# A change to a kernel

A Trainium2 kernel in raw Bass. Each change is traced through the code before it is run; then its result is given, and at the end why.

## The inputs

From the reference program:

~~~python
D_MODEL = 1024
BATCH = 1
SEQ = 256
DEPTH = 1
A_HEADS = 8
A_HEAD_DIM = 64
IDX_HEADS = 8
IDX_DIM = 32
TOPK_MAX = 256
Q_BLOCK = 128
REL_BUCKETS = 32
REL_MAX_DIST = 128
B_HEADS = 4
B_KEY_DIM = 128
B_VAL_DIM = 128
CHUNK = 64
N_EXPERTS = 32
TOP_K = 4
D_FF = 1024
SWIGLU_LIMIT = 7.0
SWIGLU_ALPHA = 1.702
EXPERT_BLOCK = 256
EPS = 1e-6
A_WIDTH = A_HEADS * A_HEAD_DIM
B_WIDTH = B_HEADS * B_VAL_DIM
IN_SPLITS = (A_WIDTH, A_WIDTH, A_WIDTH,
             IDX_HEADS * IDX_DIM, IDX_HEADS, IDX_DIM,
             B_HEADS * B_KEY_DIM, B_HEADS * B_KEY_DIM,
             B_WIDTH, B_WIDTH,
             D_MODEL, D_MODEL)
IN_WIDTH = sum(IN_SPLITS)
kernel_name = "hybrid_dsa_hgrn2_moe_block"
_drawn_inputs = setup_inputs
def setup_inputs(seed: int = 0) -> dict:
    key = jax.random.key(seed)
    ks = jax.random.split(key, 18)
    nrm = jax.random.normal
    f32 = jnp.float32
    return {
        "x": nrm(ks[0], (BATCH, SEQ, D_MODEL), f32),
        "w_in": nrm(ks[1], (DEPTH, D_MODEL, IN_WIDTH), f32) * D_MODEL ** -0.5,
        "w_up_a": nrm(ks[2], (DEPTH, A_WIDTH, D_MODEL), f32) * A_WIDTH ** -0.5,
        "w_up_b": nrm(ks[3], (DEPTH, B_WIDTH, D_MODEL), f32) * B_WIDTH ** -0.5,
        "w_out": nrm(ks[4], (DEPTH, D_MODEL, D_MODEL), f32) * D_MODEL ** -0.5,
        "norm_mix": 1.0 + 0.1 * nrm(ks[5], (DEPTH, D_MODEL), f32),
        "norm_ffn": 1.0 + 0.1 * nrm(ks[6], (DEPTH, D_MODEL), f32),
        "norm_final": 1.0 + 0.1 * nrm(ks[7], (D_MODEL,), f32),
        "hgrn_norm": 1.0 + 0.1 * nrm(ks[8], (DEPTH, B_HEADS, B_VAL_DIM), f32),
        "lb_logits": 0.5 * nrm(ks[9], (DEPTH + 1, B_HEADS * B_KEY_DIM), f32),
        "rel_bias": 0.5 * nrm(ks[10], (REL_BUCKETS, A_HEADS), f32),
        "w_router": nrm(ks[11], (DEPTH, D_MODEL, N_EXPERTS), f32) * D_MODEL ** -0.5,
        "b_router": 0.01 * nrm(ks[12], (DEPTH, N_EXPERTS), f32),
        "w_gu": nrm(ks[13], (DEPTH, N_EXPERTS, D_MODEL, 2 * D_FF), f32) * D_MODEL ** -0.5,
        "b_gu": 0.01 * nrm(ks[14], (DEPTH, N_EXPERTS, 2 * D_FF), f32),
        "w_down": nrm(ks[15], (DEPTH, N_EXPERTS, D_FF, D_MODEL), f32) * D_FF ** -0.5,
        "b_down": 0.01 * nrm(ks[16], (DEPTH, N_EXPERTS, D_MODEL), f32),
    }
def setup_inputs(seed=0):
    import zlib
    import numpy as np
    out = dict(_drawn_inputs(seed))
    spreads = {}
    factors = {'b_gu': 8.0, 'b_down': 8.0}
    for name, (base, spread) in spreads.items():
        noise = np.random.default_rng([zlib.crc32(name.encode()), seed]).standard_normal(out[name].shape)
        drawn = base * np.exp(spread * noise) if base else spread * noise
        out[name] = __import__('jax').numpy.asarray(drawn.astype(out[name].dtype))
    for name, factor in factors.items():
        out[name] = (out[name] * factor).astype(out[name].dtype)
    return out
~~~

## The kernel

This version passes the check below. Parts that the changes do not touch are left out, as marked.

~~~python
import math
from contextlib import ExitStack
import numpy as np
import concourse.bass as bass
from concourse import mybir
F32 = mybir.dt.float32
F32R = mybir.dt.float32r
I32 = mybir.dt.int32
U32 = mybir.dt.uint32
ALU = mybir.AluOpType
ACT = mybir.ActivationFunctionType
AX = mybir.AxisListType
P = 128
D, S = 1024, 256
NT = S // P
NJ = D // P
AH, AD = 8, 64
# ... lines 18 to 20 left out
NE, TOP_K, FF = 32, 4, 1024
# ... lines 22 to 24 left out
SLOTS = 64
MAX_ITEMS = NE + S * TOP_K // SLOTS
TAB = 64
# ... lines 28 to 64 left out
def t5_bucket(dist):
    exact = BUCKETS // 2
    if dist < exact:
        return max(dist, 0)
    return min(exact + int(math.log(dist / exact) / math.log(MAX_DIST / exact) * (BUCKETS - exact)),
# ... lines 70 to 80 stand in the diff
        np.broadcast_to(np.arange(S + SLOTS), (P, S + SLOTS)), cols,
        i[:, None] % NE == np.arange(NE)[None, :]], axis=1).astype(np.float32)
    levels = np.zeros((P, LEVELS, P // 2), np.int32)
# ... lines 84 to 88 left out
    onehot = np.zeros((BUCKETS, PITCH + 1), np.float32)
# ... lines 90 to 92 left out
def build(nc, x, w_in, w_up_a, w_up_b, w_out, norm_mix, norm_ffn, norm_final, hgrn_norm, lb_logits,
          rel_bias, w_router, b_router, w_gu, b_gu, w_down, b_down, consts, levels, onehot, out):
    ctx = ExitStack()
    with ctx:
        def sb(name, words, dt=F32, parts=P):
            return ctx.enter_context(nc.sbuf_tensor(name, [parts, words], dt))
        def sem(name):
            return ctx.enter_context(nc.semaphore(name))
# ... lines 101 to 108 left out
        x_sb = sb("x_sb", NT * D)
        hT_region = sb("hT_region", NJ * S)
        hg = sb("hg", 4096)
        qk_silu = sb("qk_silu", CHUNK)
        idx_region = sb("idx_region", 1536)
        work = sb("work", NT * D)
        work0 = sb("work0", AH * P)
        va_region = sb("va_region", NT * 512)
# ... lines 117 to 125 stand in the diff
        bias_region, vb_region = bias_vb[:, 0:3072], bias_vb[:, 3072:CHUNK]
        homes = [ring[:, n, :] for n in range(SLOTS_IN_RING)] + [sig_ab[:, :], qk_silu[:, :], bias_vb[:, :], hg[:, :]]
        wr_sb = lvl[:, 0:NJ * NE].bitcast(F32)
        table = score[0:1, 0:2 * TAB + 1].bitcast(I32)
        psum = ctx.enter_context(nc.psum_tensor("psum", [P, 8, 512], F32))
        rel_rows = nc.dram_tensor("rel_rows", (AH, SHIFTS, PITCH + 1), F32)
        def banks(a, b):
# ... lines 133 to 141 stand in the diff
        hT_low = x_r[:, :].rearrange("p (j t) -> p j t", j=NJ)
        x_high, x_low, ident_r = x_r[:, :], work_r[:, :], idx_r[:, 1024:1024 + P]
        mergedT = hT_region[:, :].rearrange("p (j t) -> p j t", j=NJ)
        perm = work[:, :].rearrange("p (r j q) -> p r j q", r=NT, j=NJ)
        relu1 = work[:, :].rearrange("p (h s) -> p h s", h=AH)
        relu0 = work0[:, :].rearrange("p (h s) -> p h s", h=AH)
# ... lines 148 to 153 left out
        v_a = va_region[:, :].rearrange("p (r c) -> p r c", r=NT)
        iqT = idx_region[:, 0:512].rearrange("p (m t) -> p m t", m=2)
        ik4 = idx_region[:, 512:512 + S]
        score1, score0 = score[:, 0:S], score[:, S:S + P]
        wT = score[96:96 + IH, 0:S]
# ... lines 159 to 169 left out
        gate_sb, lin_sb, xgT_sb = (hT_region[:, i * 512:(i + 1) * 512] for i in range(3))
        act_sb, actT_sb = gate_sb, lin_sb
        sig_sb, y_sb = va_region[:, 512:1024], x_sb[:, 1536:2048]
        combT_sb, gatesT_sb = idx_region[:, 832:832 + NT * P], idx_region[:, 1152:1152 + NT * P]
        xg_sb, final_gain = va_region[:, 0:512], work0[:, 0:D]
        out_sb = hT_region[:, :].rearrange("p (r d) -> p r d", r=NT)
        pick = idx_region[:, 0:128].rearrange("p (r s) -> p r s", r=NT)
# ... lines 177 to 179 left out
        h2 = perm
        h2T = mergedT
        at = [0]
        def take(n):
            at[0] += n
            return tiny[:, at[0] - n:at[0]]
        g_mix, ss, rs, ms = take(NJ), take(NT), take(NT), take(2 * NT)
        lb0, lb1, lbm, lb, lb_rest = (take(BH) for _ in range(5))
        tiny_lb = tiny[:, at[0] - 5 * BH:at[0] - 3 * BH]
        g_hgrn = take(BH)
        w_idx = take(NT * IH).rearrange("p (r h) -> p r h", r=NT)
        top8 = take(8)
        row_max, den = {r: take(AH) for r in range(NT)}, {r: take(AH) for r in range(NT)}
        o_ss, o_rs = take(NT * BH), take(NT * BH)
        router_b = take(NE)
        r_logits = take(NT * NE).rearrange("p (r e) -> p r e", r=NT)
        r_top = take(NT * 8).rearrange("p (r k) -> p r k", r=NT)
        r_idx = take(NT * 8).rearrange("p (r k) -> p r k", r=NT)
        r_neg, r_den = take(NT), take(NT)
        r_gate = take(NT * TOP_K).rearrange("p (r k) -> p r k", r=NT)
        sel_pad = take((NT + 1) * NE)
# ... lines 201 to 209 stand in the diff
        x_in = [sem("x_in0"), sem("x_in1")]
        consts_in, gain_in, params_in, rel_in, cell_zero = (
# ... lines 212 to 221 left out
        down_used, router_w_in = sem("down_used"), sem("router_w_in")
        squares, rs_ready, pool_step = sem("squares"), sem("rs_ready"), sem("pool_step")
# ... lines 224 to 243 left out
                             "yb_mm", "yb_ready"))
        up_a_mm, up_a_ready = sem("up_a_mm"), sem("up_a_ready")
# ... lines 246 to 257 stand in the diff
            sem(n) for n in ("pick_ready", "comb_ready", "gate_ready", "act_ready"))
        sigm_ready, xg_ready, actT_ready, combT_ready, y_ready = (
            sem(n) for n in ("sigm_ready", "xg_ready", "actT_ready", "combT_ready", "y_ready"))
        gather_mm, actT_mm, combT_mm, y_mm, all_mm = (
            sem(n) for n in ("gather_mm", "actT_mm", "combT_mm", "y_mm", "all_mm"))
# ... lines 263 to 284 left out
        def _(sp):
            for r in range(NT):
                sp.dma_start(xr[:, r, :], x[0, r * P:(r + 1) * P, :]).then_inc(x_in[r], 16)
            for n in range(SPLIT):
                s = slot_of(n)
                if n == 1:
                    for dst, src in [
                        (tiny_lb, lb_logits), (g_hgrn, hgrn_norm), (lvl[:, :], levels),
                        (router_b, b_router.partition_broadcast(P).rearrange("p a e -> p (a e)")),
                    ]:
                        sp.dma_start(dst, src).then_inc(params_in, 16)
                if n == 2:
                    sp.wait_ge(rel_row_ready, 1)
                    sp.dma_start(rel_rows.ap(), rel_row.unsqueeze(1).broadcast_to([AH, SHIFTS, PITCH + 1])).then_inc(
                        rel_stored, 16)
                if n == RAW + 1:
                    sp.wait_ge(rel_stored, 16)
                    for r, dst in ((1, bias1), (0, bias0)):
                        keys = (r + 1) * P
                        for a in range(0, P, SHIFTS):
                            src = bass.AP(rel_rows, S - 1 - r * P - a,
# ... lines 306 to 357 left out
            sp.wait_ge(out_mm, 2 * NT)
# ... lines 359 to 375 left out
            sp.wait_ge(table_ready, 1)
# ... lines 377 to 388 left out
        def _(pe):
# ... lines 390 to 401 left out
            def keep_warm(n, bank):
                for _ in range(n):
                    mm(psum[:, bank, 0:P], ident, ident, start=True, stop=True, skip_group_check=True)
# ... lines 405 to 607 left out
            def up(n, m, y_high, y_low):
                high, low = split_parts(n, UP_FORM)
                dst = psum[:, m // 2, (m % 2) * S:(m % 2 + 1) * S]
                cols = slice(m * P, (m + 1) * P)
                tok = [slice(k * S, (k + 1) * S) for k in range(4)]
# ... lines 613 to 620 left out
            dst = banks(6, 8).rearrange("p (h t) -> p h t", h=BH)
            for h in range(BH):
                for r in range(NT):
                    last = nc.tensor.transpose(dst[:, h, r * P:(r + 1) * P], ob[:, r, h, :], ident)
# ... lines 625 to 649 left out
            for r, half in halves:
                cols = slice(r * D + half * 512, r * D + (half + 1) * 512)
                mm(psum[:, 4 + 2 * r + half, :], ident_r, x_high[:, cols], start=True, stop=False,
                   skip_group_check=True)
                last = mm(psum[:, 4 + 2 * r + half, :], ident_r, x_low[:, cols], start=False, stop=True,
                          skip_group_check=True)
            last.then_inc(y_mm, 1)
# ... lines 657 to 672 stand in the diff
            for r, half in halves:
                for m in range(NJ):
                    s = slot_of(len(ORDER) + 2 + m // 4)
# ... lines 676 to 684 left out
                        last.then_inc(w_used[s], 1)
                last.then_inc(out_mm, 1)
# ... lines 687 to 695 stand in the diff
            mm(psum[:, 1, 0:3 * NE], before, sel_pad, start=True, stop=False, skip_group_check=True)
            mm(psum[:, 1, NE:3 * NE], ones, sel[:, 0, :].unsqueeze(1).broadcast_to([P, 2, NE]), start=False, stop=False,
# ... lines 698 to 700 left out
            keep_warm(3, 3)
            def gather(r):
                for half in range(2):
                    last = mm(psum[half * 64:half * 64 + 64, 3, :], pick[:, r, :],
                              h2[:, r, 4 * half:4 * half + 4, :].rearrange("p j q -> p (j q)"),
                              start=(r == 0), stop=(r == NT - 1), skip_group_check=True)
                if r == NT - 1:
                    last.then_inc(xg_mm, 1)
            def gather_T():
                for c in range(4):
                    last = nc.tensor.transpose(psum[:, 3, c * P:(c + 1) * P], xg_sb[:, c * P:(c + 1) * P], ident)
                last.then_inc(gather_mm, 1)
            def combine(r, half):
# ... lines 714 to 731 stand in the diff
                pe.wait_ge(xg_ready, i + 1)
                for c in range(4):
                    pe.wait_ge(gu_loaded[p][c], t * 16 + 16)
                    for b in range(2):
                        for jj in range(2):
                            j = 2 * c + jj
                            a = ((j % 4) * 2 + j // 4) * SLOTS
                            for half in range(2):
                                last = mm(psum[half * 64:half * 64 + 64, b, :], xgT_sb[:, a:a + SLOTS],
# ... lines 741 to 745 left out
                    if c == 2:
                        pe.wait_ge(comb_ready, i + 1)
                        for b in range(2):
                            for half in range(2):
                                rows = slice((2 * b + half) * NE, (2 * b + half + 1) * NE)
# ... lines 751 to 756 left out
                pe.wait_ge(pick_ready, i + 2)
                gather(0)
                pe.wait_ge(act_ready, i + 1)
                for c in range(4):
                    last = nc.tensor.transpose(psum[:, 2, c * P:(c + 1) * P], act_sb[:, c * P:(c + 1) * P], ident)
                last.then_inc(actT_mm, 1)
                gather(1)
                for r in range(NT):
                    tr = nc.tensor.transpose(psum[:, 0, r * P:(r + 1) * P], comb[:, r, :], ident)
                tr.then_inc(combT_mm, 1)
                pe.wait_ge(actT_ready, i + 1)
                for c in range(2):
# ... lines 769 to 772 left out
                    for k in range(4):
                        m = 4 * c + k
                        a = (m % 4) * P + (m // 4) * SLOTS
                        for half in range(2):
                            last = mm(psum[half * 64:half * 64 + 64, 2, :], actT_sb[:, a:a + SLOTS],
                                      slot4(DOWN_HOME[p][c])[:, k, half * 512:(half + 1) * 512], start=(m == 0), stop=(m == NJ - 1),
                                      skip_group_check=True)
                    if c == 0:
                        last.then_inc(down_used, 1)
                        pe.wait_ge(xg_rows_ready, i + 2)
# ... lines 783 to 787 left out
            pe.wait_ge(xg_ready, n_trips * 2 + 1)
# ... lines 789 to 802 left out
        def _(act):
            f = nc.scalar.activation
            act.dma_start(cst[:, :], consts).then_inc(consts_in, 16)
# ... lines 806 to 815 left out
            def take_high(n, half=0):
                s = slot_of(n)
                if n < SPLIT:
                    act.wait_ge(w_loaded[s], 16 * turn_of(n))
                    f(slot_r[high_slot(n)][:, :], ring[:, s, :], ACT.Copy).then_inc(high_ready, 1)
                else:
                    act.wait_ge(half_loaded[s][half], 16 * half_turn(n))
                    words = slice(half * HALF, (half + 1) * HALF)
                    f(slot_r[high_slot(n)][:, words], ring[:, s, words], ACT.Copy).then_inc(high_ready, 1)
            for r in range(NT):
                act.wait_ge(hT_ready, r + 1)
                cols = slice(r * P, (r + 1) * P)
                f(hT_high[:, :, cols], hT[:, :, cols], ACT.Copy).then_inc(hT_high_ready, 1)
# ... lines 829 to 841 left out
            f(qk_region[:, 0:1024], proj(1), ACT.Copy).then_inc(evacuated[1], 1)
            act.wait_ge(score_mm, 1)
            f(work[:, :], banks(4, 8), ACT.Relu, scale=ID ** -0.5).then_inc(relu_ready, 1)
            take_high(4)
            chunk_done(2)
            f(kT, proj(2).rearrange("p (m t) -> p m t", m=4), ACT.Copy).then_inc(evacuated[0], 1)
            act.wait_ge(score_mm, 2)
            f(work0[:, :].rearrange("p (g k) -> p g k", g=4), psum[:, 4:8, 0:2 * P], ACT.Relu,
# ... lines 850 to 852 left out
            f(va_region[:, :], proj(3), ACT.Copy).then_inc(evacuated[1], 1)
# ... lines 854 to 868 left out
            f(vb_region, proj(6), ACT.Copy).then_inc(evacuated[0], 1)
            take_high(8, 0)
            take_high(8, 1)
            def copy_probsT(rnd):
                act.wait_ge(probsT_mm, rnd + 1)
                src = banks(4, 6).rearrange("p (h s q) -> p h s q", h=4, s=2)
                f(pT0[:, 4 * rnd:4 * rnd + 4, P:S], src[:, :, 0, :], ACT.Copy)
                f(pT1[:, 4 * rnd:4 * rnd + 4, :], src[:, :, 1, :], ACT.Copy).then_inc(probsT_ready, 1)
# ... lines 877 to 887 left out
            f(pT0[:, :, 0:P], banks(4, 6).rearrange("p (h q) -> p h q", h=AH), ACT.Copy).then_inc(probsT_ready, 1)
            take_high(10, 0)
# ... lines 890 to 896 stand in the diff
            take_high(11, 1)
            chunk_done(10)
# ... lines 899 to 902 left out
            f(hk, banks(6, 8), ACT.Square).then_inc(o_squared, 1)
            act.dma_start(wr_sb, w_router[0].rearrange("(p j) e -> p (j e)", j=NJ)).then_inc(router_w_in, 16)
# ... lines 905 to 909 left out
            f(y_b_high, hf, ACT.Copy).then_inc(y_b_high_ready, 1)
            f(ident_r, ident, ACT.Copy).then_inc(x_high_ready, 1)
            act.wait_ge(x_back, 32)
            f(x_high, work[:, :], ACT.Copy).then_inc(x_high_ready, 1)
            act.wait_ge(y_mm, 1)
            for g in range(4):
                rows = slice(g * NE, (g + 1) * NE)
# ... lines 917 to 944 stand in the diff
            def item(i):
                act.wait_ge(gate_ready, i + 1)
                f(sig_sb, gate_sb, ACT.Sigmoid, scale=ALPHA).then_inc(sigm_ready, 1)
                act.wait_ge(actT_mm, i + 1)
# ... lines 949 to 956 stand in the diff
                item(t * 2)
                item(t * 2 + 1)
# ... lines 959 to 962 left out
            for r in range(NT):
                act.wait_ge(gained, 2 * (r + 1))
                act.wait_ge(final_rs, r + 1)
                f(out_sb[:, r, 512:D], out_sb[:, r, 512:D], ACT.Copy, scale=rs[:, r:r + 1]).then_inc(out_ready_act, 1)
# ... lines 967 to 969 left out
        def _(dve):
            v = nc.vector
            steps = [0]
            def link(ins):
                steps[0] += 1
                ins.then_inc(dve_step, 1)
                dve.wait_ge(dve_step, steps[0])
            def bc(ap, shape):
                return ap.broadcast_to(shape)
            for r in range(NT):
                dve.wait_ge(rs_ready, r + 1)
                v.tensor_scalar(perm[:, r], xr[:, r, :].rearrange("p (q j) -> p j q", j=NJ), rs[:, r:r + 1], None,
                                ALU.mult).then_inc(xn_ready, 1)
            dve.wait_ge(gain_in, 16)
            for r in range(NT):
                dve.wait_ge(xT_done, r + 1)
                v.tensor_tensor(hT[:, :, r * P:(r + 1) * P], banks(2 * r, 2 * r + 2).rearrange("p (j t) -> p j t", j=NJ),
                                bc(g_mix.unsqueeze(2), [P, NJ, P]), ALU.mult).then_inc(hT_ready, 1)
# ... lines 988 to 991 left out
            v.tensor_tensor(lb0, lb0, lbm, ALU.subtract)
            v.tensor_tensor(lb1, lb1, lbm, ALU.subtract).then_inc(lb_shifted, 1)
            for r in range(NT):
                dve.wait_ge(hT_high_ready, r + 1)
                cols = slice(r * P, (r + 1) * P)
                v.tensor_tensor(hT_low[:, :, cols], hT[:, :, cols], hT_high[:, :, cols].bitcast(F32),
                                ALU.subtract).then_inc(hT_low_ready, 1)
            def take_low(n, half=0):
                dve.wait_ge(high_ready, parts_before(n) + half + 1)
                words = slice(0, CHUNK) if n < SPLIT else slice(half * HALF, (half + 1) * HALF)
                v.tensor_tensor(slot_r[slot_of(n)][:, words], ring[:, slot_of(n), words],
                                slot_r[high_slot(n)][:, words].bitcast(F32), ALU.subtract).then_inc(low_ready, 1)
# ... lines 1004 to 1016 left out
            def top_keys(n, r, sc, relu, between=None):
# ... lines 1018 to 1030 left out
                v.tensor_tensor(own, own, noncausal, ALU.add).then_inc(masks_ready, 1)
            take_low(2)
            dve.wait_ge(wT_mm, 1)
            v.tensor_scalar(w_idx, psum[:, 4, 0:NT * IH].rearrange("p (r h) -> p r h", r=NT), IH ** -0.5, None,
                            ALU.mult).then_inc(evacuated[0], 1)
# ... lines 1036 to 1041 left out
            v.scalar_tensor_tensor(hq, proj(4), BD ** -0.5, hq, ALU.mult, ALU.mult).then_inc(evacuated[0], 1)
            take_low(6, 0)
            take_low(6, 1)
            def biased_logits(n, r, bias):
# ... lines 1046 to 1048 left out
                v.scalar_tensor_tensor(probs[r], banks(4, 8)[:, 0:AH * keys].rearrange("p (h s) -> p h s", h=AH),
                                       AD ** -0.5, bias, ALU.mult, ALU.add).then_inc(logits_ready, 1)
            def row_maxima(n, r):
                dve.wait_ge(logits_ready, n + 1)
                link(v.tensor_reduce(row_max[r], probs[r], AX.X, ALU.max))
                v.tensor_scalar(row_max[r], row_max[r], -1.0, None, ALU.mult).then_inc(max_ready, 1)
# ... lines 1055 to 1062 left out
            v.tensor_scalar(hk, hf, -1.0, 1.0, ALU.mult, ALU.add).then_inc(hgrn_ready, 1)
# ... lines 1064 to 1070 left out
            v.tensor_tensor(hq, hq, hf, ALU.mult).then_inc(level_ready, 1)
# ... lines 1072 to 1075 left out
            def next_level(l, products):
# ... lines 1077 to 1094 left out
                v.tensor_tensor(k2[:, :, 0, :], k2[:, :, 0, :], bc(pairs[:, :, 1:2], [P, nb, size]),
                                ALU.mult).then_inc(level_ready, 1)
                dve.wait_ge(level_ready, l + 2)
                return grown
            def normalise(n, r):
# ... lines 1100 to 1102 left out
                v.tensor_tensor(probs[r], probs[r], bc(den[r].unsqueeze(2), [P, AH, keys]),
                                ALU.mult).then_inc(probs_ready, 1)
# ... lines 1105 to 1109 left out
            v.tensor_tensor(silu_g, proj(7), silu_g, ALU.mult).then_inc(evacuated[1], 1)
# ... lines 1111 to 1120 left out
            v.tensor_tensor(y_a_low, banks(4, 6), y_a_high.bitcast(F32), ALU.subtract).then_inc(y_a_low_ready, 1)
# ... lines 1122 to 1128 left out
            v.tensor_reduce(o_ss, hk.rearrange("p (g e) -> p g e", e=BD), AX.X, ALU.add).then_inc(o_squares, 1)
            dve.wait_ge(o_rs_ready, 1)
            o3 = hq.rearrange("p (g e) -> p g e", e=BD)
            v.tensor_tensor(o3, banks(6, 8).rearrange("p (g e) -> p g e", e=BD),
                            bc(o_rs.unsqueeze(2), [P, NT * BH, BD]), ALU.mult).then_inc(o_normed, 1)
# ... lines 1134 to 1136 left out
            for h in range(BH):
                cols = slice(h * S, (h + 1) * S)
                last = v.scalar_tensor_tensor(hf[:, cols], banks(6, 8)[:, cols], g_hgrn[:, h:h + 1], silu_g[:, cols],
                                              ALU.mult, ALU.mult)
            last.then_inc(yb_ready, 1)
            dve.wait_ge(y_b_high_ready, 1)
            v.tensor_tensor(y_b_low, hf, y_b_high.bitcast(F32), ALU.subtract).then_inc(y_b_low_ready, 1)
            for n in range(2):
                dve.wait_ge(evacuated[n], len(ORDER) // 2)
            for b in range(NJ // 2):
                cols = slice(b * 512, (b + 1) * 512)
# ... lines 1148 to 1151 left out
                v.tensor_tensor(sig_a[:, cols], psum[:, b, :], sig_a[:, cols], ALU.mult).then_inc(up_a_ready, 1)
            dve.wait_ge(up_a_ready, NJ // 2)
            for b in range(NJ // 2):
                cols = slice(b * 512, (b + 1) * 512)
                dve.wait_ge(merge_mm, b + 1)
                if b:
                    dve.wait_ge(merge_ready, b)
# ... lines 1159 to 1173 stand in the diff
                link(v.tensor_copy(r_idx[:, r, :], itiny[:, r * 8:(r + 1) * 8]))
                link(v.tensor_tensor(choice[:, r], bc(iota[:, 0:NE].unsqueeze(1), [P, TOP_K, NE]),
# ... lines 1176 to 1197 stand in the diff
                link(v.scalar_tensor_tensor(n_over, counts, float(c * SLOTS), n_over, ALU.is_gt, ALU.add))
            link(v.tensor_tensor_scan(cum, n_over, sel_pad[:, NT * NE:], 0.0, ALU.add, ALU.add))
            link(v.tensor_scalar(odd_steps, iota[0:1, 0:S * TOP_K // SLOTS:2], cum[0:1, NE - 1:NE], None, ALU.is_lt))
# ... lines 1201 to 1222 stand in the diff
            for r in range(NT):
                last = v.tensor_tensor(choice_g[:, r], choice[:, r], bc(r_gate[:, r, :].unsqueeze(2), [P, TOP_K, NE]),
                                       ALU.mult)
            link(last)
            for r in range(NT):
# ... lines 1228 to 1233 stand in the diff
                e_next = dve.value_load(table[0:1, bass.ds(i + 1, 1)], min_val=0, max_val=NE - 1)
                s0_next = dve.value_load(table[0:1, bass.ds(i + (TAB + 1), 1)], min_val=0, max_val=S)
# ... lines 1236 to 1242 stand in the diff
                dve.wait_ge(y_mm, i + 1)
                for r in range(NT):
                    v.tensor_scalar(comb[:, r, :].rearrange("p (a s) -> p a s", a=2),
                                    bc(iota[:, bass.ds(s0, SLOTS)].unsqueeze(1), [P, 2, SLOTS]),
                                    pos[:, r, bass.ds(e, 1)], gates[:, r, bass.ds(e, 1)], ALU.is_equal, ALU.mult)
                v.tensor_copy(which_expert, bc(expert_ident[:, bass.ds(e, 1)], [P, SLOTS])).then_inc(comb_ready, 1)
# ... lines 1249 to 1253 left out
                v.scalar_tensor_tensor(lin_sb, lin_sb, 1.0, gate_sb, ALU.add, ALU.mult).then_inc(moe_dve, 1)
                dve.wait_ge(moe_dve, i * 2 + 2)
# ... lines 1256 to 1263 stand in the diff
            dve.wait_ge(gatesT_mm, 1)
            v.tensor_copy(gatesT_sb, psum[:, 3, 0:NT * P]).then_inc(gatesT_ready, 1)
            dve.wait_ge(final_gain_in, 16)
            for n in range(2 * NT):
                dve.wait_ge(final_ss, n + 1)
                cols = slice((n % 2) * 512, (n % 2 + 1) * 512)
                v.tensor_tensor(out_sb[:, n // 2, cols], psum[:, 4 + n, :], final_gain[:, cols],
                                ALU.mult).then_inc(gained, 1)
            for r in range(NT):
                dve.wait_ge(gained, 2 * r + 1)
                dve.wait_ge(final_rs, r + 1)
                v.tensor_scalar(out_sb[:, r, 0:512], out_sb[:, r, 0:512], rs[:, r:r + 1], None,
                                ALU.mult).then_inc(out_ready, 1)
        @block.gpsimd
        def _(pool):
            g = nc.gpsimd
            steps = [0]
            def root(dst, src, width, n, done):
                g.tensor_scalar(src, src, 1.0 / width, EPS, ALU.mult, ALU.add).then_inc(pool_step, 1)
                steps[0] += 1
                pool.wait_ge(pool_step, steps[0])
                g.tensor_tensor(dst, src, minus_half.broadcast_to([P, n]), ALU.pow).then_inc(done, 1)
# ... lines 1286 to 1288 left out
            for r in range(NT):
                pool.wait_ge(squares, r + 1)
                root(rs[:, r:r + 1], ss[:, r:r + 1], D, 1, rs_ready)
            pool.wait_ge(bias_in, 16 * 2 * P // SHIFTS)
            for n, (sc, bias, keys) in enumerate(((score1, bias1, S), (score0, bias0, P))):
                pool.wait_ge(masks_ready, n + 1)
                g.tensor_tensor(bias, bias, sc.unsqueeze(1).broadcast_to([P, AH, keys]), ALU.add).then_inc(bias_ready, 1)
# ... lines 1296 to 1298 left out
            g.tensor_tensor(x_low, work[:, :], x_high.bitcast(F32), ALU.subtract).then_inc(x_low_ready, 1)
# ... lines 1300 to 1302 left out
            def mean_root(r, done):
                g.tensor_scalar(ms[:, 2 * r:2 * r + 1], ms[:, 2 * r:2 * r + 1], ms[:, 2 * r + 1:2 * r + 2], EPS,
                                ALU.add, ALU.add).then_inc(pool_step, 1)
                steps[0] += 1
                pool.wait_ge(pool_step, steps[0])
                g.tensor_tensor(rs[:, r:r + 1], ms[:, 2 * r:2 * r + 1], minus_half, ALU.pow).then_inc(done, 1)
# ... lines 1309 to 1333 left out
~~~

## The check

Each version is built for the chip and then run in the instruction-level simulator with its race detector on. The run must end, and the outputs must be finite and agree with the reference within bounds. A version can fail by a data race, a semaphore race, a deadlock, NaN or inf, wrong values, a read of memory that it has not written, or a refusal by the build. The simulator fills memory that was never written with NaN and refuses most reads of bytes that still belong to an earlier tile. The race detector takes semaphore waits and drains, with what follows from them, as order. Queue order serves between TensorE's matmuls and transposes, except in the row-tile case below; on another engine it does not order a compute instruction's write after an earlier compute instruction's read, whatever the distance. It also counts as data races, when nothing orders them, two engines on one PSUM bank and 32-partition quadrant, reads included; two matmuls from different row tiles of one tiling mode into one bank and quadrant; and two Pool instructions in which different Q7 cores both read or both write the same 16 partitions, the cores being counted from each operand's start partition. A wait on an engine's compute instruction covers its earlier compute instructions. Most reads of SBUF or PSUM bytes last written under another tensor's name are refused, padding included.

## Change 1, to the kernel above

~~~diff
--- before.py
+++ after.py
@@ -70,11 +70,7 @@
                BUCKETS - 1)
 def shape_constants():
     i = np.arange(P)
-    cols = np.zeros((P, 4), np.float32)
-    cols[:, 0] = i - NE
-    cols[:, 1] = np.where(i < NE, i, 0)
-    cols[:, 2] = i >= NE
-    cols[:, 3] = -0.5
+    cols = np.full((P, 1), -0.5, np.float32)
     consts = np.concatenate([
         np.eye(P), i[:, None] < i[None, :], np.ones((P, P)),
         np.where(i[None, :] <= i[:, None], 0.0, NONCAUSAL),
@@ -117,9 +113,9 @@
         score = sb("score", S + P)
         sig_ab = sb("sig_ab", CHUNK)
         bias_vb = sb("bias_vb", CHUNK)
-        cst = sb("cst", 4 * P + S + SLOTS + 4 + NE)
+        cst = sb("cst", 4 * P + S + SLOTS + 1 + NE)
         lvl = sb("lvl", LEVELS * P // 2, I32)
-        tiny = sb("tiny", 480)
+        tiny = sb("tiny", 488)
         itiny = sb("itiny", 8 * NT, U32)
         qk_region, silu_g = qk_silu[:, 0:3072], qk_silu[:, 3072:CHUNK]
         sig_a, sig_b = sig_ab[:, 0:NJ * S], sig_ab[:, NJ * S:CHUNK]
@@ -133,9 +129,8 @@
             return psum[:, a:b, :].rearrange("p b n -> p (b n)")
         ident, before, ones, noncausal = (cst[:, i * P:(i + 1) * P] for i in range(4))
         iota = cst[:, 4 * P:4 * P + S + SLOTS]
-        over_idx, first_expert, is_over, minus_half = (
-            cst[:, 4 * P + S + SLOTS + i:4 * P + S + SLOTS + i + 1] for i in range(4))
-        expert_ident = cst[:, 4 * P + S + SLOTS + 4:4 * P + S + SLOTS + 4 + NE]
+        minus_half = cst[:, 4 * P + S + SLOTS:4 * P + S + SLOTS + 1]
+        expert_ident = cst[:, 4 * P + S + SLOTS + 1:4 * P + S + SLOTS + 1 + NE]
         xr = x_sb[:, :].rearrange("p (r d) -> p r d", r=NT)
         hT = hg[:, 0:2048].rearrange("p (j t) -> p j t", j=NJ)
         hT_high = hT_r[:, :].rearrange("p (j t) -> p j t", j=NJ)
@@ -201,9 +196,12 @@
         sel = sel_pad[:, 0:NT * NE].rearrange("p (r e) -> p r e", r=NT)
         gates = take(NT * NE).rearrange("p (r e) -> p r e", r=NT)
         pos = take(NT * NE).rearrange("p (r e) -> p r e", r=NT)
-        n_over, cum, le = (score[:, S + i * NE:S + (i + 1) * NE] for i in range(3))
-        items = take(4)
-        odd_steps, half_over = le[0:1, 0:MAX_ITEMS // 2 - NE // 2], items[0:1, 3:4]
+        n_over, cum, le = score[:, S:S + NE], score[:, S + NE:S + 2 * NE], score[:, S + 2 * NE:S + 4 * NE]
+        odd_steps, half_over = le[0:1, 0:MAX_ITEMS // 2 - NE // 2], le[0:1, NE - 1:NE]
+        g_ffn = take(NJ)
+        over = MAX_ITEMS - NE + 1
+        over_le = work0[0:1, 256:256 + over * NE].rearrange("p (k e) -> p k e", k=over)
+        over_e, over_before, over_none = (le[0:1, i * over:(i + 1) * over] for i in range(3))
         choice = work0[:, 0:256].rearrange("p (r k e) -> p r k e", r=NT, k=TOP_K)
         choice_g = work0[:, 256:512].rearrange("p (r k e) -> p r k e", r=NT, k=TOP_K)
         merge_b = work0[:, 0:512]
@@ -246,12 +244,12 @@
         merge_mm, merge_ready, out_mm = sem("merge_mm"), sem("merge_ready"), sem("out_mm")
         ffn_gain_in, moe_bias_in, final_gain_in = (
             sem(n) for n in ("ffn_gain_in", "moe_bias_in", "final_gain_in"))
-        h2T_ready = [sem("h2T_ready0"), sem("h2T_ready1")]
+        h2T_ready, h2T_ready_act = sem("h2T_ready"), sem("h2T_ready_act")
         h2_ready, h2T_mm, router_mm, router_max, router_exp, sel_ready, pos_mm = (
             sem(n) for n in ("h2_ready", "h2T_mm", "router_mm", "router_max",
                              "router_exp", "sel_ready", "pos_mm"))
-        items_ready, items_mm, table_ready, n_trips_ready = (
-            sem(n) for n in ("items_ready", "items_mm", "table_ready", "n_trips_ready"))
+        table_ready, n_trips_ready = sem("table_ready"), sem("n_trips_ready")
+        h2_ready_act, wr_ready, pick0_ready = sem("h2_ready_act"), sem("wr_ready"), sem("pick0_ready")
         xg_mm, xg_rows_ready, gates_ready, gatesT_mm, gatesT_ready = (
             sem(n) for n in ("xg_mm", "xg_rows_ready", "gates_ready", "gatesT_mm", "gatesT_ready"))
         pick_ready, comb_ready, gate_ready, act_ready = (
@@ -657,16 +655,16 @@
             def h2_transposes(r):
                 dst = banks(2 * r, 2 * r + 2).rearrange("p (j t) -> p j t", j=NJ)
                 for j in range(NJ):
-                    if r == 1 and j == 4:
-                        keep_warm(2, 1)
                     if j % 4 == 0:
-                        pe.wait_ge(h2_ready, 2 * r + j // 4 + 1)
+                        pe.wait_ge(h2_ready_act if j else h2_ready, r + 1)
                     last = nc.tensor.transpose(dst[:, j, :], h2[:, r, j, :], ident)
-                last.then_inc(h2T_mm, 1)
+                    if j % 4 == 3:
+                        last.then_inc(h2T_mm, 1)
             def router(r):
-                pe.wait_ge(router_w_in, 16)
-                pe.wait_ge(h2T_ready[r], 2)
+                pe.wait_ge(wr_ready, 1)
                 for j in range(NJ):
+                    if j % 4 == 0:
+                        pe.wait_ge(h2T_ready_act if j else h2T_ready, r + 1)
                     last = mm(psum[:, 2 * r, 0:NE], h2T[:, j, r * P:(r + 1) * P],
                               wr_sb[:, j * NE:(j + 1) * NE], start=(j == 0), stop=(j == NJ - 1))
                 last.then_inc(router_mm, 1)
@@ -687,9 +685,8 @@
                 if (r, half) == halves[-2]:
                     h2_transposes(0)
             router(0)
-            keep_warm(5, 1)
             h2_transposes(1)
-            keep_warm(3, 1)
+            keep_warm(2, 1)
             router(1)
             keep_warm(6, 3)
             pe.wait_ge(sel_ready, NT)
@@ -714,18 +711,16 @@
                 rows = slice(half * SLOTS, (half + 1) * SLOTS)
                 return mm(psum[:, 4 + 2 * r + half, :], combT_sb[rows, r * P:(r + 1) * P], y_sb[rows, :],
                           start=False, stop=True, skip_group_check=True)
+            pe.wait_ge(pick0_ready, 1)
+            gather(0)
             pe.wait_ge(pick_ready, 1)
-            gather(0)
             gather(1)
             keep_warm(2, 0)
             pe.wait_ge(n_trips_ready, 1)
             n_trips = pe.value_load(table[0:1, 2 * TAB:2 * TAB + 1], min_val=NE // 2, max_val=MAX_ITEMS // 2)
             pe.wait_ge(xg_rows_ready, 1)
             gather_T()
-            keep_warm(1, 0)
-            pe.wait_ge(items_ready, 1)
-            mm(psum[0:1, 2, 0:P], items[:, 0:1], ident, start=True, stop=True)
-            mm(psum[0:1, 2, P:2 * P], items[:, 1:2], ident, start=True, stop=True).then_inc(items_mm, 1)
+            keep_warm(2, 0)
             pe.wait_ge(moe_bias_in, 128)
             def item(t, p):
                 i = t * 2 + p
@@ -890,7 +885,7 @@
             take_high(10, 1)
             act.wait_ge(ya_mm, 1)
             f(y_a_high, banks(4, 6), ACT.Copy).then_inc(ya_ready, 1)
-            act.dma_start(va_region[:, :], norm_ffn[0].partition_broadcast(P)).then_inc(ffn_gain_in, 16)
+            act.dma_start(g_ffn, norm_ffn[0].rearrange("(p j) -> p j", j=NJ)).then_inc(ffn_gain_in, 16)
             chunk_done(9)
             f(sig_a[:, 1024:2048], proj(9), ACT.Sigmoid).then_inc(evacuated[1], 1)
             take_high(11, 0)
@@ -917,28 +912,31 @@
                 act.dma_start(bias_gu[rows, :], b_gu[0][:, (g // 2) * FF:(g // 2 + 1) * FF]).then_inc(moe_bias_in, 16)
                 act.dma_start(bias_dn[rows, :], b_down[0][:, (g % 2) * 512:(g % 2 + 1) * 512]).then_inc(moe_bias_in, 16)
             def copy_h2T(r):
-                act.wait_ge(h2T_mm, r + 1)
+                act.wait_ge(h2T_mm, 2 * r + 2)
                 f(h2T[:, 4:8, r * P:(r + 1) * P], psum[:, 2 * r + 1, :].rearrange("p (j t) -> p j t", j=4),
-                  ACT.Copy).then_inc(h2T_ready[r], 1)
+                  ACT.Copy).then_inc(h2T_ready_act, 1)
             for n in range(2 * NT):
                 if n == 2 * NT - 1:
                     copy_h2T(0)
                 act.wait_ge(out_mm, n + 1)
+                if n % 2:
+                    r = n // 2
+                    f(h2[:, r, 4:8], banks(4 + 2 * r, 6 + 2 * r).rearrange("p (q j) -> p j q", j=NJ)[:, 4:8],
+                      ACT.Copy).then_inc(h2_ready_act, 1)
                 if n:
                     act.wait_ge(squares, NT + n)
                 f(work0[:, 512:1024], psum[:, 4 + n, :], ACT.Square, scale=D ** -0.5,
                   accum_out=ms[:, n:n + 1]).then_inc(squares, 1)
             copy_h2T(1)
+            act.wait_ge(xg_mm, 1)
+            f(xg_sb, psum[:, 3, :], ACT.Copy).then_inc(xg_rows_ready, 1)
             act.wait_ge(router_max, NT)
             for r in range(NT):
                 last = f(r_gate[:, r, :], r_top[:, r, 0:TOP_K], ACT.Exp, bias=r_neg[:, r:r + 1],
                          accum_out=r_den[:, r:r + 1])
             last.then_inc(router_exp, 1)
-            act.wait_ge(xg_mm, 1)
-            f(xg_sb, psum[:, 3, :], ACT.Copy).then_inc(xg_rows_ready, 1)
-            act.wait_ge(gather_mm, 1)
-            f(xgT_sb, psum[:, 3, :], ACT.Copy).then_inc(xg_ready, 1)
             act.wait_ge(gates_ready, 1)
+            act.wait_ge(table_ready, 1)
             act.dma_start(final_gain, norm_final.partition_broadcast(P)).then_inc(final_gain_in, 16)
             act.wait_ge(n_trips_ready, 1)
             n_trips = act.value_load(table[0:1, 2 * TAB:2 * TAB + 1], min_val=NE // 2, max_val=MAX_ITEMS // 2)
@@ -949,8 +947,8 @@
                 f(actT_sb, psum[:, 2, :], ACT.Copy).then_inc(actT_ready, 1)
                 act.wait_ge(combT_mm, i + 1)
                 f(combT_sb, psum[:, 0, 0:NT * P], ACT.Copy).then_inc(combT_ready, 1)
-                act.wait_ge(gather_mm, i + 2)
-                f(xgT_sb, psum[:, 3, :], ACT.Copy).then_inc(xg_ready, 1)
+                act.wait_ge(xg_mm, i + 2)
+                f(xg_sb, psum[:, 3, :], ACT.Copy).then_inc(xg_rows_ready, 1)
                 act.wait_ge(y_mm, i + 2)
                 f(y_sb, psum[:, 2, :], ACT.Copy).then_inc(y_ready, 1)
             with act.Fori(0, n_trips) as t:
@@ -1159,15 +1157,14 @@
                 link(v.tensor_tensor(merge_b, psum[:, b, :], sig_b[:, cols], ALU.mult))
                 v.tensor_tensor(hT_region[:, cols], merge_b, sig_a[:, cols], ALU.add).then_inc(merge_ready, 1)
             dve.wait_ge(ffn_gain_in, 16)
-            def norm_ffn_half(r, half):
-                tiles = slice(4 * half, 4 * half + 4)
-                stream = banks(4 + 2 * r, 6 + 2 * r).rearrange("p (q j) -> p j q", j=NJ)
-                gain = va_region[:, :].rearrange("p (q j) -> p j q", j=NJ)
-                v.scalar_tensor_tensor(h2[:, r, tiles], stream[:, tiles], rs[:, r:r + 1], gain[:, tiles],
-                                       ALU.mult, ALU.mult).then_inc(h2_ready, 1)
+            dve.wait_ge(router_w_in, 16)
+            wr3 = wr_sb.rearrange("p (j e) -> p j e", j=NJ)
+            v.tensor_tensor(wr3, wr3, bc(g_ffn.unsqueeze(2), [P, NJ, NE]), ALU.mult).then_inc(wr_ready, 1)
             def route(r):
                 dve.wait_ge(router_mm, r + 1)
-                link(v.tensor_tensor(r_logits[:, r, :], psum[:, 2 * r, 0:NE], router_b, ALU.add))
+                dve.wait_ge(rs_ready, NT + r + 1)
+                link(v.scalar_tensor_tensor(r_logits[:, r, :], psum[:, 2 * r, 0:NE], rs[:, r:r + 1], router_b,
+                                            ALU.mult, ALU.add))
                 link(v.max(r_top[:, r, :], r_logits[:, r, :]))
                 link(v.max_index(itiny[:, r * 8:(r + 1) * 8], r_top[:, r, :], r_logits[:, r, :]))
                 v.tensor_scalar(r_neg[:, r:r + 1], r_top[:, r, 0:1], -1.0, None, ALU.mult).then_inc(router_max, 1)
@@ -1176,22 +1173,31 @@
                                      bc(r_idx[:, r, 0:TOP_K].unsqueeze(2), [P, TOP_K, NE]), ALU.is_equal))
                 v.tensor_reduce(sel[:, r, :], choice[:, r].rearrange("p k e -> p e k"), AX.X, ALU.add).then_inc(sel_ready, 1)
             v.memset(sel_pad[:, NT * NE:], 0.0)
-            for r in range(NT):
-                dve.wait_ge(rs_ready, NT + r + 1)
-                norm_ffn_half(r, 0)
-                norm_ffn_half(r, 1)
-                dve.wait_ge(h2T_mm, r + 1)
+            v.tensor_copy(table[0:1, 0:NE], iota[0:1, 0:NE])
+            v.memset(table[0:1, TAB:TAB + NE], 0)
+            def rows_out(r):
+                dve.wait_ge(out_mm, 2 * r + 2)
+                v.tensor_copy(h2[:, r, 0:4], banks(4 + 2 * r, 6 + 2 * r).rearrange("p (q j) -> p j q", j=NJ)[:, 0:4]
+                              ).then_inc(h2_ready, 1)
+            def copy_h2T(r):
+                dve.wait_ge(h2T_mm, 2 * r + 1)
                 v.tensor_copy(h2T[:, 0:4, r * P:(r + 1) * P],
-                              psum[:, 2 * r, :].rearrange("p (j t) -> p j t", j=4)).then_inc(h2T_ready[r], 1)
+                              psum[:, 2 * r, :].rearrange("p (j t) -> p j t", j=4)).then_inc(h2T_ready, 1)
+            rows_out(0)
+            copy_h2T(0)
+            rows_out(1)
+            copy_h2T(1)
             for r in range(NT):
                 route(r)
             dve.wait_ge(sel_ready, NT)
             link(v.tensor_scalar(pos, sel, -1.0e4, 1.0e4, ALU.mult, ALU.add))
             dve.wait_ge(pos_mm, 1)
             link(v.tensor_tensor(pos, pos, psum[:, 1, 0:NT * NE].rearrange("p (r e) -> p r e", r=NT), ALU.add))
-            for r in range(NT):
-                last = v.tensor_scalar(pick[:, r, :], iota[:, 0:SLOTS], pos[:, r, 0:1], None, ALU.is_equal)
-            last.then_inc(pick_ready, 1)
+            def first_pick(r):
+                return v.tensor_scalar(pick[:, r, :], iota[:, 0:SLOTS], pos[:, r, 0:1], rs[:, r:r + 1], ALU.is_equal,
+                                       ALU.mult)
+            first_pick(0).then_inc(pick0_ready, 1)
+            first_pick(1).then_inc(pick_ready, 1)
             counts = psum[:, 1, 2 * NE:3 * NE]
             link(v.tensor_scalar(n_over, counts, float(SLOTS), None, ALU.is_gt))
             for c in range(2, S // SLOTS):
@@ -1201,22 +1207,13 @@
             link(v.tensor_reduce(half_over, odd_steps, AX.X, ALU.add))
             v.tensor_scalar(table[0:1, 2 * TAB:2 * TAB + 1], half_over, float(NE // 2), None,
                             ALU.add).then_inc(n_trips_ready, 1)
-            link(v.tensor_scalar(le, cum, over_idx, None, ALU.is_le))
-            link(v.tensor_reduce(items[:, 0:1], le, AX.X, ALU.add))
-            link(v.tensor_tensor(le, le, cum, ALU.mult))
-            link(v.tensor_reduce(items[:, 2:3], le, AX.X, ALU.max))
-            link(v.tensor_scalar(items[:, 3:4], items[:, 0:1], float(NE), float(S // SLOTS), ALU.is_equal, ALU.mult))
-            link(v.tensor_tensor(items[:, 0:1], items[:, 0:1], first_expert, ALU.add))
-            link(v.tensor_scalar(items[:, 0:1], items[:, 0:1], float(NE - 1), None, ALU.min))
-            link(v.tensor_tensor(items[:, 1:2], over_idx, items[:, 2:3], ALU.subtract))
-            link(v.tensor_scalar(items[:, 1:2], items[:, 1:2], 1.0, is_over, ALU.add, ALU.mult))
-            link(v.tensor_scalar(items[:, 1:2], items[:, 1:2], 0.0, float(S // SLOTS - 1), ALU.max, ALU.min))
-            v.tensor_tensor(items[:, 1:2], items[:, 1:2], items[:, 3:4], ALU.max).then_inc(items_ready, 1)
-            dve.wait_ge(items_mm, 1)
-            v.tensor_copy(table[0:1, 0:TAB], psum[0:1, 2, 0:TAB])
-            v.tensor_scalar(table[0:1, TAB:2 * TAB], psum[0:1, 2, P:P + TAB], float(SLOTS), None,
-                            ALU.mult).then_inc(table_ready, 1)
-            dve.wait_ge(table_ready, 1)
+            g_rows = g_ffn.rearrange("p (h c) -> p c h", h=2)
+            def rows_to_columns(n):
+                dve.wait_ge(gather_mm, n)
+                v.tensor_tensor(xgT_sb.rearrange("p (c h s) -> p c h s", c=4, h=2),
+                                psum[:, 3, :].rearrange("p (c h s) -> p c h s", c=4, h=2),
+                                bc(g_rows.unsqueeze(3), [P, 4, 2, SLOTS]), ALU.mult).then_inc(xg_ready, 1)
+            rows_to_columns(1)
             dve.wait_ge(router_exp, 1)
             link(v.reciprocal(r_den, r_den))
             link(v.tensor_tensor(r_gate, r_gate, bc(r_den.unsqueeze(2), [P, NT, TOP_K]), ALU.mult))
@@ -1228,6 +1225,19 @@
                 last = v.tensor_reduce(gates[:, r, :], choice_g[:, r].rearrange("p k e -> p e k"), AX.X, ALU.add)
             link(last)
             v.tensor_copy(gates4, bc(gates.unsqueeze(2), [P, NT, 4, NE])).then_inc(gates_ready, 1)
+            cum_row = bc(cum[0:1, :].unsqueeze(1), [1, over, NE])
+            link(v.tensor_tensor(over_le, cum_row, bc(iota[0:1, 0:over].unsqueeze(2), [1, over, NE]), ALU.is_le))
+            link(v.tensor_reduce(over_e, over_le, AX.X, ALU.add))
+            link(v.tensor_tensor(over_le, over_le, cum_row, ALU.mult))
+            link(v.tensor_reduce(over_before, over_le, AX.X, ALU.max))
+            link(v.tensor_tensor(over_before, iota[0:1, 0:over], over_before, ALU.subtract))
+            link(v.tensor_scalar(over_before, over_before, 1.0, float(S // SLOTS - 1), ALU.add, ALU.min))
+            link(v.tensor_scalar(over_none, over_e, float(NE), float(S // SLOTS), ALU.is_equal, ALU.mult))
+            link(v.tensor_tensor(over_before, over_before, over_none, ALU.max))
+            v.tensor_scalar(table[0:1, NE:NE + over], over_e, float(NE - 1), None, ALU.min)
+            v.tensor_scalar(table[0:1, TAB + NE:TAB + NE + over], over_before, float(SLOTS), None,
+                            ALU.mult).then_inc(table_ready, 1)
+            dve.wait_ge(table_ready, 1)
             n_trips = dve.value_load(table[0:1, 2 * TAB:2 * TAB + 1], min_val=NE // 2, max_val=MAX_ITEMS // 2)
             def item(t, p):
                 i = t * 2 + p
@@ -1236,7 +1246,7 @@
                 dve.wait_ge(xg_mm, i + 1)
                 for r in range(NT):
                     last = v.tensor_scalar(pick[:, r, :], iota[:, bass.ds(s0_next, SLOTS)],
-                                           pos[:, r, bass.ds(e_next, 1)], None, ALU.is_equal)
+                                           pos[:, r, bass.ds(e_next, 1)], rs[:, r:r + 1], ALU.is_equal, ALU.mult)
                 last.then_inc(pick_ready, 1)
                 e = dve.value_load(table[0:1, bass.ds(i, 1)], min_val=0, max_val=NE - 1)
                 s0 = dve.value_load(table[0:1, bass.ds(i + TAB, 1)], min_val=0, max_val=S)
@@ -1256,8 +1266,7 @@
                 dve.wait_ge(sigm_ready, i + 1)
                 v.tensor_tensor(act_sb.rearrange("p (q m) -> p m q", q=4), lin_sb.rearrange("p (m q) -> p m q", q=4),
                                 sig_sb.rearrange("p (m q) -> p m q", q=4), ALU.mult).then_inc(act_ready, 1)
-                dve.wait_ge(xg_mm, i + 2)
-                v.tensor_copy(xg_sb, psum[:, 3, :]).then_inc(xg_rows_ready, 1)
+                rows_to_columns(i + 2)
             with dve.Fori(0, n_trips) as t:
                 item(t, 0)
                 item(t, 1)
~~~

### Trace

1. Hunks in order.
- Constants: `cols` goes from 4 columns to 1; `cst` is 3 words narrower, `tiny` goes 480 to 488, `minus_half` and `expert_ident` move.
- Views: `le` widens to 64 words; `items` goes; `g_ffn`, `over` = 48 - 32 + 1 = 17, `over_le` in `work0[0:1, 256:800]`, and `over_e`, `over_before`, `over_none` come in.
- Semaphores: `h2T_ready`, `h2T_ready_act`, `h2_ready_act`, `wr_ready`, `pick0_ready`; `items_ready` and `items_mm` go.
- PE: `h2_transposes` waits on two semaphores and increments `h2T_mm` twice per r; `router` waits per half; `keep_warm` calls change; `gather(0)` waits on `pick0_ready`; the items matmuls into bank 2 go.
- ACT: `g_ffn` load; a new Copy out of banks 4+2r and 5+2r into `h2[:, r, 4:8]`; ACT now fills `xg_sb`; `final_gain` waits on `table_ready`.
- DVE: `wr_sb` scaled by `g_ffn`; `rs` enters `route` and `pick`; `rows_out` reads banks 4+2r and 5+2r; `table` is built on DVE; `rows_to_columns` fills `xgT_sb`.

2. Layout. `consts` has 512 + 320 + 1 + 32 = 865 columns, and `cst` has 865. `tiny` loses 4 words and gains 8, so the need grows by 4 against 8 added. `le` ends at 256 + 128 = 384, the width of `score`. The three `over_*` views end at `le` word 51. `table` holds words 0:129 of `score`, apart from `le`. All of it fits.

3. Which PSUM bytes do the two new readers of the residual stream touch? Both use `banks(4 + 2 * r, 6 + 2 * r).rearrange("p (q j) -> p j q", j=NJ)`. The element is d = 8q + j with q in 0..127.
- DVE `rows_out` takes j = 0..3: d = 0..3, 8..11, up to 1019.
- The ACT Copy takes j = 4..7: d = 4..7, up to 1023.
- d below 512 lies in bank 4+2r and the rest in bank 5+2r, so each instruction reads both banks on all 128 partitions.

4. What does each wait on for r = 0?
- DVE: `dve.wait_ge(out_mm, 2 * r + 2)`, that is `out_mm` >= 2, then `tensor_copy` from banks 4 and 5.
- ACT at n = 1: `act.wait_ge(out_mm, n + 1)`, also `out_mm` >= 2, then directly the Copy from banks 4 and 5, then `act.wait_ge(squares, NT + n)` and the Square on bank 5.
- One PE increment releases both engines.

5. Does any earlier or later wait order them?
- The DVE lines from `merge_ready` to `rows_out(0)` are printed. They wait on `ffn_gain_in`, `router_w_in` and `out_mm`. None of these follows the ACT Copy, and `out_mm` = 2 does not follow ACT's Square at n = 0 on bank 4 by any printed line.
- In the passing version `dve.wait_ge(rs_ready, NT + r + 1)` stood before `norm_ffn_half`. `rs_ready` comes from Pool's `mean_root`, which consumes `ms`, the result of ACT's Squares. That wait put DVE's read after ACT's reads. It has moved into `route`, after both `rows_out` calls.
- ACT's loop waits on `out_mm`, on its own `squares`, and at n = 3 on `h2T_mm` >= 2. It never waits on `h2_ready` before n = 1.
- The Trainium skill, "PSUM — Partial Sum Buffer", states that a ScalarE read and a VectorE read on one bank and quadrant collide even at disjoint columns, and the check counts such a pair as a race.
- So at r = 0 the DVE copy and the ACT Copy, and also the Squares on banks 4 and 5, are unordered on every schedule.

6. The last trip, r = 1. DVE `rows_out(1)` follows `h2T_mm` >= 1 and `out_mm` >= 4. ACT at n = 3 follows `h2T_mm` >= 2 and `out_mm` >= 4. `h2T_mm` = 2 implies `h2_ready` >= 1, which covers `rows_out(0)` only. Banks 6 and 7 carry the same unordered pair.

7. Is anything met before step 5? `wr3` is scaled after `ffn_gain_in` = 16 and `router_w_in` = 16, both SBUF inputs starting at partition 0. The `g_ffn` DMA has the shape [128, 8], element 8p + j, which matches row 8q + j of `wr_sb`. The early writes into `table` use `score` words 0:96; their order after the last readers of `score1` rests on lines that are left out. The fp32 to int32 copy writes SBUF, a legal target.

8. `h2T` counts. `h2T_mm` reaches 1 and 2 for r = 0, then 3 and 4. DVE waits for 1 and 3 and reads bank 2r while PE writes bank 2r+1. ACT waits for 2 and 4 and reads bank 2r+1. `router(0)` writes bank 0 after `h2T_ready` >= 1, which is DVE's read of bank 0.

9. The removed `keep_warm` calls carried no waits. `keep_warm(2, 1)` writes bank 1 after `router(0)`, which waited for `h2T_ready_act` >= 1, ACT's read of bank 1. `keep_warm(6, 3)` follows `router(1)` and `h2T_ready_act` >= 2, which frees bank 3.

10. Bank 3 in the gather chain. `gather(0)` follows `pick0_ready`, which follows `pos_mm`, and so both transposes that waited for all of `h2`. ACT copies `xg_sb` after `xg_mm` >= 1; `gather_T` waits for `xg_rows_ready` >= 1; DVE reads after `gather_mm` >= 1; PE's item 0 waits for `xg_ready` >= 1. In item i: `xg_mm` i+2, ACT copy, `xg_rows_ready` i+2, `gather_mm` i+2, `xg_ready` i+2. For i = 47 the values are 49, and PE's final wait is 24 * 2 + 1 = 49. ACT's new wait on `xg_mm` comes after `combT_mm`, which PE issues after `gather(1)`, so no cycle forms.

11. Router exponent order. ACT now waits for `xg_mm` before the Exp. DVE waits for `router_exp` only after `pick_ready` and `rows_to_columns(1)`, and `gather_mm` = 1 needs `n_trips_ready`, issued earlier by DVE. The chain runs forward.

12. Table. Entries 0..48 and 64..112 are written. The last look-ahead, i = 47, loads entries 48 and 112, both inside. `over_le` overwrites `choice_g` after `link(last)` on its reduce. `final_gain` overwrites `work0` after `table_ready`, which follows the linked readers of `over_le`. `over_e` overwrites `odd_steps` after its linked reduce. It also covers `half_over` (word 31, inside `over_before`), whose reader increments `n_trips_ready`; PE waited for that before `gather_mm` = 1, which DVE waits for first.

13. Values. `rs` enters through `pick` and the logits, and the gain through `wr3` and `g_rows`, with j = 4h + c matching the column layout `((j % 4) * 2 + j // 4) * SLOTS`. `rs` for r is ready before `first_pick`, since `route` waits for `rs_ready` >= 3 and 4.

14. Weighing. Layout, counts, the gather chain and the table close on printed waits. The fault found first is the pair in step 5: DVE's `rows_out(0)` and ACT's Copy and Square read banks 4 and 5 with only `out_mm` >= 2 before both, which is unordered on every schedule and comes before the router. The repeat on banks 6 and 7 comes second. The run is expected to stop on a PSUM bank data race.

Verdict before the run: it fails with a data race (chance of passing: 4 in 100).

### Result

The version failed with a data race.

~~~text
PsumBankConflict: PSUM bank conflict (core 0): DVE READ(psum) and the earlier Activation READ(psum) both use PSUM bank 4, partitions 0-31, and nothing orders them: the earlier instruction is Activation instruction #83 and engine DVE is only synchronized with Activation instructions through #74.
Prior Instruction I-2315 : ACT Activation wait:S[out_mm]>=1 out=[dt.float32@work0_set+512:[[1024, 128], [1, 512]], dt.float32@tiny_set+12:[[488, 128], [1, 1]]] in=[dt.float32@psum_set+2048:[[4096, 128], [1, 512]], 0, 0.03125, 0] func=ActivationFunctionType.Square  update:S[squares]++1
Current Instruction I-2723 : DVE TensorCopy wait:S[out_mm]>=2 out=[dt.float32@work_set:[[2048, 128], [1, 512]]] in=[dt.float32@psum_set+2048:[[4096, 128], [1, 4], [8, 128]]]  update:S[h2_ready]++1
~~~

## Trying a fix

Step 5 found it. DVE's TensorCopy in `rows_out(0)` (I-2723, `out_mm` >= 2) and ACT's Square at n = 0 (I-2315, #83, `out_mm` >= 1) both read bank 4, while DVE knows Activation only through #74. The repair must also cover the Copy, bank 5 and r = 1.

~~~diff
--- before.py
+++ after.py
@@ -1178,4 +1178,5 @@
             def rows_out(r):
                 dve.wait_ge(out_mm, 2 * r + 2)
+                dve.wait_ge(squares, NT + 2 * r + 2)
                 v.tensor_copy(h2[:, r, 0:4], banks(4 + 2 * r, 6 + 2 * r).rearrange("p (q j) -> p j q", j=NJ)[:, 0:4]
                               ).then_inc(h2_ready, 1)
~~~

`squares` reaches 4 and 6 after the second Square of r = 0 and r = 1, and each wait also covers ACT's earlier Copy, so all four banks are ordered. ACT needs `h2T_mm` >= 2 only before n = 3, after `h2_ready` = 1 is possible, so no cycle forms. All increments of `squares` are on ACT's Squares, which run in order, and this keeps the semaphore safe. The remaining risk is a hidden race in the early `table` writes or the new gather chain. Chance of passing: 76 in 100.

The patched version passed the check.

The run confirms that waiting for `squares` 4 and 6 orders both engines on banks 4 to 7, and that no cycle or second fault shows; the patched version was not run on a chip. The two counts include `NT` earlier increments on left-out lines. It cures the fault: DVE's copy now comes after ACT's reads of the same r. An ACT wait on `h2_ready` before its Copy and Square at odd n would not be enough alone: the reported Square, at n = 0, comes earlier, so DVE would still have to wait for the Square at even n, with `squares` >= `NT + 2 * r + 1` (not run).

## Why change 1 failed

The rule is the check's, and the Trainium skill, "PSUM — Partial Sum Buffer", agrees: two engines on one bank and quadrant collide, reads included. Before the change, `dve.wait_ge(rs_ready, NT + r + 1)` stood ahead of DVE's reads in `norm_ffn_half`; the change moved it into `route`.

A chip would be harmed where the reads overlap in time: that page reports status 1004 and wrong data for colliding readers. The closest overlap is likely the ACT Copy at n = 1, released by the same increment as DVE (not run).

The trace in hindsight. Step 5 decided it: it holds, and it found that the `rs_ready` wait had left the path to `rows_out`. Steps 4 and 14 set the ACT Copy at n = 1 beside the Squares; that pair was not reported, as the run stopped on the Square at n = 0. In step 12, "It also covers `half_over`" fits only `over_before`: `over_e` is `le` words 0 to 16, and `half_over` is word 31. The repeat on banks 6 and 7 in step 6 was not reached in the failing version; the patched version orders it by `squares` >= 6. Step 5's link from the Squares through `mean_root` to `rs_ready`, step 7's `score1` order, and the increments of `pos_mm` and, inside the items, of `gather_mm` in step 10 rested partly on left-out lines. The patched version keeps the early `table` writes, which settles step 7's doubt for the check.

To carry over. When a PSUM evacuation is split between ScalarE and VectorE, or a wait ahead of one is moved, list the banks each access pattern spans and check that a semaphore orders the two engines on every shared bank and quadrant. A common wait on the matmul's semaphore orders neither reader after the other.
